# A change to a kernel

A Trainium2 kernel in raw Bass. Each change is traced through the code before it is run; then its result is given, and at the end why.

## The inputs

From the reference program:

~~~python
D_MODEL = 1024
BATCH = 1
SEQ = 1024
DEPTH = 1
DEC_BATCH = 8
DEC_SEQ = 1
PAST_LEN = 8192
PAGE_SIZE = 128
MIX_W = D_MODEL // 2
CHUNK = 128
A_GROUPS = 4
CONV_B = 3
POOL_WINDOWS = (2, 4, 8, 16)
POOL_CTX = 15
CONV_D = 31
N_BRANCH = 4
N_GROUPS_MOE = 4
EXPERTS_PER_GROUP = 8
N_EXPERTS = N_GROUPS_MOE * EXPERTS_PER_GROUP
TOP_K = 2
D_EXPERT = D_MODEL // 4
MOE_BLOCK = 128
EPS = 1e-6
D_IN = 2 * MIX_W + 3 * MIX_W + MIX_W + 2 * MIX_W + N_BRANCH * D_MODEL
SPLITS = (MIX_W, 2 * MIX_W, 3 * MIX_W, 4 * MIX_W, 5 * MIX_W, 6 * MIX_W, 7 * MIX_W, 8 * MIX_W)
kernel_name = 'hybrid_gmlp_conv_pool_conformer_hmoe_step'
~~~

The reference program's inputs, by name, type and shape:

~~~text
x_prompt: float32 [1, 1024, 1024]
x_sample: float32 [8, 1, 1024]
state_conv_b: float32 [1, 8, 2, 512]
state_pool: float32 [1, 8, 15, 512]
state_conv_d: float32 [1, 8, 30, 512]
c_prompt: float32 [1, 1024]
c_sample: float32 [8, 1024]
w_mod: float32 [1, 1024, 6144]
b_mod: float32 [1, 6144]
norm1_g: float32 [1, 1024]
norm2_g: float32 [1, 1024]
w_in: float32 [1, 1024, 8192]
a_ln_g: float32 [1, 512]
a_ln_b: float32 [1, 512]
a_ws: float32 [1, 4, 128, 128]
a_bs: float32 [1, 4, 128]
conv_b_w: float32 [1, 3, 512]
pool_w: float32 [1, 4, 128, 128]
pool_scale: float32 [1, 512]
conv_d_w: float32 [1, 31, 512]
conv_d_b: float32 [1, 512]
d_ln_g: float32 [1, 512]
d_ln_b: float32 [1, 512]
w_branch: float32 [1, 4, 512, 1024]
w_out: float32 [1, 1024, 1024]
w_rg: float32 [1, 1024, 4]
b_rg: float32 [1, 4]
w_re: float32 [1, 1024, 32]
b_re: float32 [1, 32]
w_eg: float32 [1, 32, 1024, 256]
w_eu: float32 [1, 32, 1024, 256]
w_ed: float32 [1, 32, 256, 1024]
final_g: float32 [1024]
~~~

## The kernel

This version passes the check below. Parts that the changes do not touch are left out, as marked.

~~~python
from contextlib import ExitStack
import numpy as np
import concourse.bass as bass
from concourse import mybir
F32 = mybir.dt.float32
F32R = mybir.dt.float32r
I32 = mybir.dt.int32
U32 = mybir.dt.uint32
ALU = mybir.AluOpType
ACT = mybir.ActivationFunctionType
AXX = mybir.AxisListType.X
P = 128
D = 1024
KD = D // P
LP = 1024
NS = 8
T = LP + NS
NT = 3
TT = T // NT
# ... lines 20 to 22 left out
CD = 31
# ... lines 24 to 26 left out
TILES = LP // P + 1
NE = 32
NG = 4
FE = 256
BLOCKS = 50
# ... lines 32 to 34 left out
WB = 4
YB = 6
EW = GUW + 2 * D
GLW = CD - 1 + T
SW = T + 32
MIX_PAIRS = {"D": 4, "A": 2, "B": 6, "C": 2}
N_GROUPS = 2 * (sum(MIX_PAIRS.values()) + 4 * KD)
# ... lines 42 to 46 left out
    at, where = 0, {}
# ... lines 48 to 57 left out
def early_columns():
    at, where = 0, {}
# ... lines 60 to 64 left out
ECOLS, _ = early_columns()
EARLY_LOADED = ECOLS["vs"][0]
def routing_columns():
    at, where = 0, {}
    for name, n in (("tri", P), ("iota", NE), ("thr", TILES), ("blocks", BLOCKS), ("after", BLOCKS), ("places", P),
                    ("pair", NPAIR), ("sign", NPAIR),
                    ("tokens", TILES), ("br", NG + NE), ("wr", KD * (NG + NE))):
        where[name] = (at, at + n)
# ... lines 73 to 79 stand in the diff
    def link(self, ins):
        ins.then_inc(self.sem, 1)
        self.n = self.n + 1
        self.eng.wait_ge(self.sem, self.n)
    def loop(self, i, first, per):
        self.base, self.first, self.per = self.n, first, per
# ... lines 86 to 88 left out
def evacuated(q):
    n = (6 if q % 2 == 0 else 4) + q // 2
    if q >= Q0["C"]:
        n += min(2, (q - Q0["C"]) // 2)
        if q % 2:
            n += min(2, (q - Q0["C"] + 1) // 2)
    return n
def build(nc, A, O):
    ctx = ExitStack()
    with ctx:
        def sem(name):
            return ctx.enter_context(nc.semaphore(name))
        def tensor(name, shape, dtype=F32, where=ctx):
            return where.enter_context(nc.sbuf_tensor(name, shape, dtype))
        sm = tensor("sm", [P, SMALL])
        wts = tensor("wts", [P, 2, TILES])
        slots = tensor("slots", [P, 2 * TILES], I32)
        block_e = tensor("block_e", [P, BLOCKS + 2], I32)
        table = tensor("table", [P, BLOCKS], I32)
        with ExitStack() as c3:
            we = tensor("we", [P, WB, EW], F32, c3)
            xg = tensor("xg", [P, 2, D], F32, c3)
# ... lines 111 to 116 left out
            g2r = tensor("g2r", [P, 2, D], F32, c3)
            fg = tensor("fg", [P, D], F32, c3)
            x1 = tensor("x1", [P, YB, D], F32, c3)
            cs = tensor("cs", [P, 8], F32, c3)
        def area(name, width, *holders):
            out = []
            for tensors in holders:
                with ExitStack() as held:
# ... lines 125 to 145 stand in the diff
        ps = ctx.enter_context(nc.psum_tensor("ps", [P, 8, 512], F32))
        def c(name):
# ... lines 148 to 151 left out
            return m[:, a:b]
        h2T = turn[:, 0:D].rearrange("p (k n) -> p k n", k=KD)
# ... lines 154 to 160 stand in the diff
        modT = c("modT").rearrange("p (n v) -> p n v", n=16)
        mod_rows = [S[:, at:at + 512] for at in (SW, SW + 512, 2 * SW + 512)]
        xT = G[:, 0:KD * T].rearrange("p (k t) -> p k t", k=KD)
# ... lines 164 to 232 left out
        grp = sem("grp")
        evac = [sem("evac0"), sem("evac1")]
# ... lines 235 to 246 left out
        dve_step = sem("dve_step")
        stored = sem("stored")
        tails_b = sem("tails_b")
# ... lines 250 to 256 stand in the diff
        r3_in = sem("r3_in")
        rows_in = sem("rows_in")
        xt_in = [sem("xt_in0"), sem("xt_in1")]
        o_prod = sem("o_prod")
        o_read = sem("o_read")
        x1_done = sem("x1_done")
        x1_out = [sem("x1_out0"), sem("x1_out1")]
        x1_sq = sem("x1_sq")
        x1_var = sem("x1_var")
        x1_rstd = sem("x1_rstd")
        h2_done = sem("h2_done")
        h2_out = [sem("h2_out0"), sem("h2_out1")]
        h2_turned = sem("h2_turned")
        h2T_done = sem("h2T_done")
        logit_prod = sem("logit_prod")
        logit_read = sem("logit_read")
# ... lines 273 to 279 stand in the diff
        table_done = sem("table_done")
        idx_done = sem("idx_done")
        xg_in = [sem("xg_in0"), sem("xg_in1")]
# ... lines 283 to 290 left out
        hmT_done = sem("hmT_done")
        y_prod = sem("y_prod")
# ... lines 293 to 299 stand in the diff
        c_sq_in, c_sq = sem("c_sq_in"), sem("c_sq")
        c_var, c_rstd = sem("c_var"), sem("c_rstd")
        c_normed, c_done = sem("c_normed"), sem("c_done")
        out_st = [sem("out_st%d" % j) for j in range(YB)]
        y12 = we[:, :, :].rearrange("p a n -> p (a n)").rearrange("p (t c n) -> p t c n", c=2, n=D)
        modd = nc.dram_tensor("mod_scratch", (2, P, 512), F32).ap()
        x1d = nc.dram_tensor("x1_scratch", (T, D), F32).ap()
        h2d = nc.dram_tensor("h2_scratch", (T, D), F32).ap()
# ... lines 308 to 322 stand in the diff
            halves = slice(2 * (vec % 2), 2 * (vec % 2) + 2)
            two_ = lambda ap: ap.rearrange("p (a n) -> p a n", a=2)
            if dst is not None:
                sp.dma_start(two_(dst), by_vector[vec // 2, 0, halves, :].partition_broadcast(P)).then_inc(done, 16)
            if dst_s is not None:
                sp.dma_start(two_(dst_s), by_vector[vec // 2, 1:NV, halves, :]).then_inc(done, 16)
        def pooled_in(ch):
            return 2 if ch % 2 == 0 else 1
        block = ctx.enter_context(nc.Block())
        @block.sync
        def _(sp):
            sp.dma_start(sm[:, 0:LOADED], A["small"]).then_inc(small_in, 16)
            def load_slab(j):
                sp.dma_start(slab[j], A["w_mod"][j]).then_inc(slab_in[j if j < 8 else j % 4], 16)
# ... lines 337 to 363 left out
            for name in ("D", "A", "gA", "B", "gB", "C", "gC", "gD"):
# ... lines 365 to 381 left out
                if name == "D":
                    sp.wait_ge(v_done, TILES)
                    sp.dma_start(O["v_s"], e("vs")[0:NS, :]).then_inc(stored, 16)
                if name == "gA":
                    sp.wait_ge(evac[1], evacuated(9))
                    sp.dma_start(O["tail_d"], gl[:, :, LP:LP + CD - 1 + NS]).then_inc(stored, 16)
            sp.wait_ge(tails_b, 1)
# ... lines 389 to 434 stand in the diff
            sp.wait_ge(h2_out[1], 16 * 4)
            def load_experts(b, place, wait):
                ex = sp.value_load(block_e[0:1, bass.ds(b, 1)], min_val=0, max_val=NE - 1)
                if wait:
                    sp.wait_ge(gu_prod, b - 3)
                sp.dma_start(we[:, place, 0:GUW], A["w_exp"][bass.ds(ex, 1), :, 0:GUW].rearrange("o p n -> (o p) n")
                             ).then_inc(we_in[place], 16)
                if wait:
                    sp.wait_ge(y_prod, b - 3)
# ... lines 444 to 451 stand in the diff
            with sp.Fori(0, NPAIR // 2 - 1) as j:
                for pair in range(2):
                    with sp.If(2 * j + pair + 2 < rest + 1):
# ... lines 455 to 462 stand in the diff
                send(sp, t)
                if t >= 1 and t + YB - 1 < TILES:
                    sp.wait_ge(out_st[t - 1], 16)
                    load_x1(sp, t + YB - 1)
            for j in range(YB):
                sp.wait_ge(out_st[j], 16 * (2 if j + YB < TILES else 1))
            sp.wait_ge(stored, 16 * 7)
        @block.tensor
        def _(pe):
            pe.wait_ge(small_in, 16)
            def mod_slab(j):
                pe.wait_ge(slab_in[j if j < 8 else j % 4], 16 if j < 8 else 16 * (j // 4))
                k = j % KD
                for q in range(4):
                    mmi = pe.matmul(ps[32 * q:32 * q + 32, 7 if j // KD == 2 else 6, :], cT[:, k, :],
# ... lines 478 to 582 left out
            group(Q0["gC"], 0, evacuated(Q0["gC"]), h3h, h3l, KD)
            pool_mix(3)
            pe.wait_ge(y_done, 3 * KW)
# ... lines 586 to 621 stand in the diff
                    mmi = pe.matmul(ps[0:n, 6, 0:36], h2T[:, k, 0:n], r("wr").rearrange("p (k n) -> p k n", k=KD)[:, k, :],
# ... lines 623 to 651 stand in the diff
            pe.wait_ge(blocks_done, 2)
            rest = pe.value_load(block_e[0:1, BLOCKS:BLOCKS + 1], min_val=0, max_val=NPAIR - 1)
            odd = pe.value_load(block_e[0:1, BLOCKS + 1:BLOCKS + 2], min_val=0, max_val=1)
            def turn(i, s, first=False):
                b = 2 * i + s
                pe.wait_ge(xg_in[s], 16 * (i + 1))
                if not first:
                    pe.wait_ge(xgT_done, b)
                for k in range(KD):
                    mmi = pe.transpose(ps[:, k // 4, (k % 4) * P:(k % 4 + 1) * P], xg[:, s, k * P:(k + 1) * P], ident)
                mmi.then_inc(turned, 1)
            def turn_hidden(b):
                pe.wait_ge(hm_done, b + 1)
                for f in range(2):
                    mmi = pe.transpose(ps[:, 4, f * P:(f + 1) * P], hm[:, f * P:(f + 1) * P], ident)
# ... lines 667 to 708 left out
        def _(act):
# ... lines 710 to 818 left out
            def silus():
                for ch in range(KW):
                    act.wait_ge(ln_norm, ch + 1)
                    act.activation(dc[:, ch, :], dc[:, ch, :], ACT.Silu, bias=c("dlb")[:, ch:ch + 1],
                                   scale=c("dlg")[:, ch:ch + 1]).then_inc(ln_y, 1)
            gates("gC", silus)
            act.wait_ge(ln_y, KW)
            act.wait_ge(grp, Q0["gD"])
            for ch in range(KW):
                act.activation(yh[:, ch, :], dc[:, ch, :], ACT.Copy).then_inc(ln_y, 1)
            gates("gD")
            act.wait_ge(grp, N_GROUPS - 1)
# ... lines 831 to 846 stand in the diff
                act.activation(h2T[:, :, 0:n].rearrange("p (a k) n -> p a k n", a=2),
# ... lines 848 to 866 stand in the diff
            rest = act.value_load(block_e[0:1, BLOCKS:BLOCKS + 1], min_val=0, max_val=NPAIR - 1)
# ... lines 868 to 893 left out
            store(2 * rest + 1, 1)
# ... lines 895 to 915 stand in the diff
                    x = x1[0:n, (t - 1) % YB, :]
                    act.activation(x, x, ACT.Copy, scale=cs[0:n, v:v + 1]).then_inc(c_normed, 1)
        @block.gpsimd
        def _(pool):
# ... lines 920 to 933 left out
            def split_lo(pr, s, wait=True):
                pool.wait_ge(raw_in, 16 * (pr + 1))
                pool.wait_ge(hi_done, 2 * pr + s + 1)
                if wait:
                    pool.wait_ge(grp, 2 * pr + s - 1)
# ... lines 939 to 944 left out
            with pool.Fori(1, N_GROUPS // 2) as i:
                for s in range(2):
# ... lines 947 to 953 stand in the diff
            pool.wait_ge(h2_out[1], 16 * 4)
            def gather(i, s, used=True):
# ... lines 956 to 960 left out
                pool.sem_inc(gathers, 1)
                pool.indirect_dma_start(
                    xg[:, s, :], None, h2d, bass.IndirectOffsetOnAxis(ap=idx[:, s:s + 1].bitcast(U32), axis=0)
                ).then_inc(xg_in[s], 16)
# ... lines 965 to 967 left out
            pool.wait_ge(blocks_done, 2)
# ... lines 969 to 973 left out
            pool.wait_ge(y_out[0], 16 * rest + 16)
# ... lines 975 to 990 stand in the diff
        def _(dve):
            steps = Steps(dve, dve_step)
            link = steps.link
            SUB, ADD, MUL = ALU.subtract, ALU.add, ALU.mult
            tt, ts, stt, cp = dve.tensor_tensor, dve.tensor_scalar, dve.scalar_tensor_tensor, dve.tensor_copy
# ... lines 996 to 1003 left out
            ts(st[0:NS, TILES - 1:TILES], ps[0:NS, 0, TILES - 1:TILES], 1.0 / D, EPS, MUL, ADD).then_inc(evac[0], 1)
# ... lines 1005 to 1168 left out
            X = PC + LP
            for ch in range(KW):
# ... lines 1171 to 1197 left out
                if ch == 1:
                    dve.wait_ge(ln_prod, 2 * KW)
                    ts(three(ln_row(1)), pset(1), 1.0 / W, EPS, MUL, ADD).then_inc(evac[1], 1)
                    dve.wait_ge(evac[1], evacuated(q + 2))
# ... lines 1202 to 1204 left out
            def normalise():
                dve.wait_ge(ln_mean, KW)
                dve.wait_ge(ln_rstd, 2)
                for ch in range(KW):
                    tt(dc[:, ch, :], dc[:, ch, :], ln_row(1), MUL).then_inc(ln_norm, 1)
            gates("gC", between=normalise)
            for ch in range(KW):
                dve.wait_ge(ln_y, KW + ch + 1)
                tt(yl[:, ch, :], dc[:, ch, :], yh[:, ch, :].bitcast(F32), SUB).then_inc(y_done, 1)
# ... lines 1214 to 1255 stand in the diff
                link(cp(z[:, 56:57], zi[:, 0:1]))
                ts(z[:, 142:143], z[:, 48:49], -1.0, None, MUL).then_inc(gexp_in, 1)
                link(ts(z[:, 116:120], r("iota")[0:n, 0:NG], z[:, 56:57], None, ALU.is_equal))
                link(tt(z[:, 64:96].rearrange("p (g e) -> p g e", g=NG), z[:, 4:36].rearrange("p (g e) -> p g e", g=NG),
                        z[:, 116:120].unsqueeze(2).to_broadcast([n, NG, 8]), MUL))
                link(dve.tensor_reduce(z[:, 96:104], z[:, 64:96].rearrange("p (g e) -> p e g", g=NG), AXX, ADD))
                link(dve.max(z[:, 104:112], z[:, 96:104]))
                link(dve.max_index(zi[:, 8:16], z[:, 104:112], z[:, 96:104]))
                tt(z[:, 144:145], z[:, 105:106], z[:, 104:105], SUB).then_inc(eexp_in, 1)
                link(cp(z[:, 112:114], zi[:, 8:10]))
# ... lines 1266 to 1283 stand in the diff
                    r("thr").unsqueeze(1).to_broadcast([P, NE, TILES]), ALU.is_gt))
            link(dve.tensor_reduce(nb, big, AXX, ADD))
            link(dve.tensor_tensor_scan(end, ones[:, 0:NE], nb, 0.0, MUL, ADD))
            link(ts(cmp_[:, 0:NE], end, r("tokens")[:, 0:1], None, ALU.is_le))
# ... lines 1288 to 1314 stand in the diff
            link(dve.tensor_reduce(rt[:, BE + 1:BE + 2], cmp_[:, 0:NPAIR], AXX, ADD))
            link(ts(block_e[:, BLOCKS:BLOCKS + 1], rt[:, BE + 1:BE + 2], -1.0, None, ADD))
# ... lines 1317 to 1323 stand in the diff
            def hidden(b, s):
                dve.wait_ge(silu_done, b + 1)
# ... lines 1326 to 1329 left out
            def copy_y(b, i, s, used=True):
# ... lines 1331 to 1333 left out
                cp(two(yb[:, s, :]), ps[:, 5:7, :]).then_inc(y_copied, 1)
# ... lines 1335 to 1344 left out
            with dve.Fori(2, NPAIR) as i:
                with dve.If(i < rest + 1):
# ... lines 1347 to 1350 left out
                    hidden(2 * i + 1, 1)
# ... lines 1352 to 1369 stand in the diff
                link(ts(rstd, total, 1.0 / D, EPS, MUL, ADD))
# ... lines 1371 to 1401 left out
    mod_const = np.zeros((4, 32, 4, 512), f)
# ... lines 1403 to 1406 left out
        ident=eye, ones=np.ones((P, P), f), cT=cT, cbw=np.moveaxis(chan(a["conv_b_w"][0], KW), 2, 1), cdw=chan(a["conv_d_w"][0], KW),
# ... lines 1408 to 1414 left out
    def cols(first, n=P):
# ... lines 1416 to 1418 left out
    for ch in range(KW):
        order += [gg + ch * P, ga + ch * P]
    order += [u + ch * P for ch in range(KW)]
    for ch in range(KW):
# ... lines 1423 to 1430 left out
    routing = np.zeros((P, R3W), f)
# ... lines 1432 to 1437 left out
    tokens = np.arange(P)[:, None] + P * np.arange(TILES)[None, :]
# ... lines 1439 to 1446 left out
        mod_const=mod_const.reshape(P, -1), w_mix=w_mix, w_gate=w_gate,
        w_out=kmaj(a["w_out"][0]), x_tok=x, routing=routing,
# ... lines 1449 to 1454 left out
    A = {k: nc.dram_tensor(k, v.shape, mybir.dt.from_np(v.dtype), kind="ExternalInput").ap() for k, v in arrays.items()}
# ... lines 1456 to 1466 left out
~~~

## The check

Each version is built for the chip and then run in the instruction-level simulator with its race detector on. The run must end, and the outputs must be finite and agree with the reference within bounds. A version can fail by a data race, a semaphore race, a deadlock, NaN or inf, wrong values, a read of memory that it has not written, or a refusal by the build. The simulator fills memory that was never written with NaN and refuses most reads of bytes that still belong to an earlier tile.

## Change 1, to the kernel above

~~~diff
--- before.py
+++ after.py
@@ -73,7 +73,7 @@
         at += n
     return where, at
 R3, R3W = routing_columns()
-BE = 150
+BE = 148
 class Steps:
     def __init__(self, eng, sem):
         self.eng, self.sem, self.n = eng, sem, 0
@@ -125,21 +125,24 @@
                     out += [tensor(*t, held) for t in tensors]
             tensor(name, [P, width])
             return out
-        h_area, h_hi, h_lo, wo_hi, wo_lo = area(
+        h_area, h_hi, h_lo, wo_hi, wo_lo, _, wo_f32 = area(
             "area_h", 2 * KD * T, [("h_f32_area", [P, 2, KD * T], F32)],
             [("h_hi", [P, KD, T], F32R), ("h_lo", [P, KD, T], F32R)],
-            [("wo_hi", [P, KD, D], F32R), ("wo_lo", [P, KD, D], F32R)])
-        y_hi, y_lo, xt, h2, turn, MK, rt, ri, r3 = area(
+            [("wo_hi", [P, KD, D], F32R), ("wo_lo", [P, KD, D], F32R)],
+            [("below_wo_f32", [P, KD, D], F32), ("wo_f32", [P, KD, D], F32)])
+        y_hi, y_lo, xt, h2, turn, MK, rt, ri, r3, in_place_end, ranked = area(
             "area_y", 2 * KW * T, [("y_hi", [P, KW * T], F32R), ("y_lo", [P, KW * T], F32R)],
             [("xt", [P, 2, D], F32), ("h2", [P, 2, D], F32), ("turn", [P, 2 * D], F32),
-             ("MK", [P, 3, TILES * NE], F32), ("rt", [P, 160], F32), ("ri", [P, 16], U32), ("r3", [P, R3W], F32)])
-        raw = tensor("raw", [P, 2, KD * P])
-        _, mod_const, w_hi, w_lo, rows = area(
+             ("MK", [P, 3, TILES * NE], F32), ("rt", [P, 152], F32), ("ri", [P, 16], U32), ("r3", [P, R3W], F32),
+             ("in_place_end", [P, 2, P], F32R), ("ranked", [P, 4 * TILES], F32)])
+        raw, in_place_most = area(
+            "area_raw", 2 * KD * P, [("raw", [P, 2, KD * P], F32)], [("in_place_most", [P, 2 * TILES - 2, P], F32R)])
+        _, mod_const, w_hi, w_lo, rows, before = area(
             "area_w", 4 * KD * P, [("below_mod_const", [P, 2 * KD * P], F32), ("mod_rows_const", [P, 4, 512], F32)],
-            [("w_hi", [P, 2, KD, P], F32R), ("w_lo", [P, 2, KD, P], F32R)], [("rows", [P, 3, D], F32)])
-        G, m_hi, in_place, in_block = area(
+            [("w_hi", [P, 2, KD, P], F32R), ("w_lo", [P, 2, KD, P], F32R)], [("rows", [P, 3, D], F32), ("before", [P, TILES + 1, NE], F32)])
+        G, m_hi, in_block = area(
             "area_G", KW * GLW + KW * T, [("G", [P, KW * GLW + KW * T], F32)], [("m_hi", [P, KD, T], F32R)],
-            [("in_place", [P, 2 * TILES, P], F32R), ("in_block", [P, 2 * TILES, BLOCKS], F32R)])
+            [("in_block", [P, 2 * TILES, BLOCKS], F32R)])
         S = tensor("S", [P, 3 * SW])
         zeros = tensor("zeros", [P, 512])
         m, m_lo = area("area_m", KD * T, [("m", [P, KD * T], F32)], [("m_lo", [P, KD, T], F32R)])
@@ -154,7 +157,11 @@
         sq = turn[:, D:2 * D]
         cmp_ = turn[:, 0:BLOCKS * NE]
         rows_s = S[:, 0:3 * D].rearrange("p (j n) -> p j n", j=3)
-        wo_raw = [raw[:, 0, :], raw[:, 1, :], S[:, 2 * SW:2 * SW + D]]
+        wo_raw = [raw[:, 0, :], raw[:, 1, :]] + [wo_f32[:, k, :] for k in range(2, KD)]
+        def in_place(j):
+            return in_place_most[:, j, :] if j < 2 * TILES - 2 else in_place_end[:, j - 2 * TILES + 2, :]
+        rsel = ranked[:, 0:2 * TILES].rearrange("p (c t) -> p c t", c=2)
+        qsel = ranked[:, 2 * TILES:4 * TILES].rearrange("p (c t) -> p c t", c=2)
         h_f = h_area[:, 1, :].rearrange("p (k t) -> p k t", k=KD)
         ident, ones = c("ident"), c("ones")
         cT = c("cT").rearrange("p (k v) -> p k v", k=KD)
@@ -250,7 +257,7 @@
         tails_p = sem("tails_p")
         m_ready = sem("m_ready")
         m_hi_done, m_lo_done = sem("m_hi_done"), sem("m_lo_done")
-        wo_in = [sem("wo_in%d" % j) for j in range(3)]
+        wo_in = [sem("wo_in%d" % j) for j in range(4)]
         wo_hi_done = sem("wo_hi_done")
         wo_lo_done = [sem("wo_lo_even"), sem("wo_lo_odd")]
         rows_s_in = sem("rows_s_in")
@@ -273,7 +280,7 @@
         gexp_in, gexp_done = sem("gexp_in"), sem("gexp_done")
         eexp_in, eexp_done = sem("eexp_in"), sem("eexp_done")
         mask_done = sem("mask_done")
-        rank_prod = sem("rank_prod")
+        rank_tile, rank_read = sem("rank_tile"), sem("rank_read")
         expert_in, expert_prod = sem("expert_in"), sem("expert_prod")
         blocks_done = sem("blocks_done")
         hot_done, table_prod = sem("hot_done"), sem("table_prod")
@@ -293,7 +300,7 @@
         y_copied = sem("y_copied")
         y_out = [sem("y_out0"), sem("y_out1")]
         gathers = sem("gathers")
-        fg_in, g2_in = sem("fg_in"), sem("g2_in")
+        fg_g2_in = sem("fg_g2_in")
         y12_in = [sem("y12_in%d" % j) for j in range(TILES)]
         x1_in = [sem("x1_in%d" % j) for j in range(YB)]
         y1_scaled = sem("y1_scaled")
@@ -308,15 +315,18 @@
         yd = nc.dram_tensor("y_scratch", (BLOCKS * P, D), F32).ap()
         def tile_rows(t):
             return (t * P, P) if t < TILES - 1 else (LP, NS)
+        ORDER = [TILES - 1] + list(range(TILES - 1))
+        def pos_rows(p):
+            return tile_rows(ORDER[p])
         def r(name):
             a, b = R3[name]
             return r3[:, a:b]
         def send(sp, t):
-            at, n = tile_rows(t)
+            at, n = pos_rows(t)
             sp.wait_ge(c_done, t + 1)
             sp.dma_start(O["y"][at:at + n, :], x1[0:n, t % YB, :]).then_inc(out_st[t % YB], 16)
         def load_x1(sp, t):
-            at, n = tile_rows(t)
+            at, n = pos_rows(t)
             sp.dma_start(x1[0:n, t % YB, :], x1d[at:at + n, :]).then_inc(x1_in[t % YB], 16)
         def load_rows(sp, dst, dst_s, vec, done):
             by_vector = modd.rearrange("s (j v) n -> s v j n", v=32)
@@ -389,46 +399,38 @@
             sp.dma_start(O["tail_b"], tail_b).then_inc(stored, 16)
             sp.wait_ge(tails_p, 1)
             sp.dma_start(O["tail_p"], tail_p).then_inc(stored, 16)
-            def load_wo(k):
-                if k >= 3:
-                    for a in range(2):
-                        sp.wait_ge(wo_lo_done[a], (k - 1 - a) // 2)
-                sp.dma_start(wo_raw[k % 3], A["w_out"][:, k, :]).then_inc(wo_in[k % 3], 16)
-            def load_x(t):
-                at, n = tile_rows(t)
-                sp.dma_start(xt[0:n, t % 2, :], A["x_tok"][at:at + n, :]).then_inc(xt_in[t % 2], 16)
+            def load_x(p):
+                at, n = pos_rows(p)
+                sp.dma_start(xt[0:n, p % 2, :], A["x_tok"][at:at + n, :]).then_inc(xt_in[p % 2], 16)
             sp.wait_ge(hi_done, N_GROUPS)
             sp.wait_ge(lo_done, N_GROUPS)
-            for k in range(3):
-                load_wo(k)
+            for k in range(2):
+                sp.dma_start(wo_raw[k], A["w_out"][:, k, :]).then_inc(wo_in[k], 16)
+            sp.wait_ge(grp, N_GROUPS - 1)
+            for k in (2, 5):
+                sp.dma_start(wo_f32[:, k:k + 3, :], A["w_out"][:, k:k + 3, :]).then_inc(wo_in[2 + k // 5], 16)
             sp.wait_ge(grp, N_GROUPS)
             sp.wait_ge(mod_stored, 32)
             vectors = (0, 2, 1)
             load_x(0)
-            for k in range(3, KD):
-                if k < 6:
-                    load_rows(sp, rows[:, k - 3, :], None, vectors[k - 3], rows_in)
-                load_wo(k)
             load_x(1)
-            sp.dma_start(r3[:, :], A["routing"]).then_inc(r3_in, 16)
-            sp.wait_ge(wo_lo_done[0], KD // 2)
-            sp.wait_ge(wo_lo_done[1], KD // 2)
-            sp.wait_ge(m_lo_done, KD)
+            for j, vec in enumerate(vectors):
+                load_rows(sp, rows[:, j, :], None, vec, rows_in)
+            sp.wait_ge(m_ready, KD)
             for j, vec in enumerate(vectors):
                 load_rows(sp, None, rows_s[0:NS, j, :], vec, rows_s_in)
-            for t in range(TILES):
-                at, n = tile_rows(t)
-                sp.wait_ge(x1_done, t + 1)
-                sp.dma_start(x1d[at:at + n, :], xt[0:n, t % 2, :]).then_inc(x1_out[t % 2], 16)
-                sp.wait_ge(h2_done, t + 1)
-                sp.dma_start(h2d[at:at + n, :], h2[0:n, t % 2, :]).then_inc(h2_out[t % 2], 16)
-                if t + 2 < TILES:
-                    sp.wait_ge(x1_out[t % 2], 16 * (t // 2 + 1))
-                    n2 = tile_rows(t + 2)[1]
-                    sp.dma_start(xt[0:n2, t % 2, :], A["x_tok"][(t + 2) * P:(t + 2) * P + n2, :]
-                                 ).then_inc(xt_in[t % 2], 16)
+            sp.dma_start(r3[:, :], A["routing"]).then_inc(r3_in, 16)
+            for p in range(TILES):
+                at, n = pos_rows(p)
+                sp.wait_ge(x1_done, p + 1)
+                sp.dma_start(x1d[at:at + n, :], xt[0:n, p % 2, :]).then_inc(x1_out[p % 2], 16)
+                sp.wait_ge(h2_done, p + 1)
+                sp.dma_start(h2d[at:at + n, :], h2[0:n, p % 2, :]).then_inc(h2_out[p % 2], 16)
+                if p + 2 < TILES:
+                    sp.wait_ge(x1_out[p % 2], 16 * (p // 2 + 1))
+                    load_x(p + 2)
             sp.wait_ge(blocks_done, 1)
-            sp.wait_ge(rank_prod, 1)
+            sp.wait_ge(rank_tile, TILES)
             sp.wait_ge(x1_out[0], 16 * 5)
             sp.wait_ge(x1_out[1], 16 * 4)
             sp.wait_ge(h2_out[0], 16 * 5)
@@ -444,8 +446,10 @@
                 sp.dma_start(we[:, place, GUW:], A["w_exp"][bass.ds(ex, 1), :, GUW:].rearrange("o p n -> (o p) n")
                              ).then_inc(wd_in[place], 16)
             for b in range(WB):
-                if b == 2:
-                    sp.wait_ge(gathers, 2)
+                if b == 1:
+                    sp.wait_ge(xg_in[0], 16)
+                elif b == 2:
+                    sp.wait_ge(xg_in[1], 16)
                     sp.wait_ge(blocks_done, 2)
                 load_experts(b, b, False)
             rest = sp.value_load(block_e[0:1, BLOCKS:BLOCKS + 1], min_val=0, max_val=NPAIR - 1)
@@ -455,8 +459,8 @@
                         for s in range(2):
                             load_experts(4 * j + 4 + 2 * pair + s, 2 * pair + s, True)
             sp.wait_ge(y_zero, 16 * 2 * (BLOCKS - MIN_BLOCKS))
-            load_rows(sp, g2r[:, 0, :], g2r[0:NS, 1, :], 3, g2_in)
-            sp.dma_start(fg[:, :], A["final_g"]).then_inc(fg_in, 16)
+            load_rows(sp, g2r[:, 0, :], g2r[0:NS, 1, :], 3, fg_g2_in)
+            sp.dma_start(fg[:, :], A["final_g"]).then_inc(fg_g2_in, 16)
             for t in range(YB):
                 load_x1(sp, t)
             for t in range(TILES):
@@ -586,36 +590,29 @@
             group(Q0["gC"] + 1, 1, evacuated(Q0["gC"] + 1), yh3, yl3, KW)
             pairs_of("gC", 1)
             pairs_of("gD")
-            def project(t):
-                at, n = tile_rows(t)
-                b = 2 * (t % 2)
-                if t < 2:
-                    pe.wait_ge(evac[t], evacuated(N_GROUPS - 2 + t) + 1)
-                else:
-                    pe.wait_ge(o_read, t - 1)
-                for k in range(KD):
-                    if t == 0:
-                        pe.wait_ge(wo_lo_done[k % 2], k // 2 + 1)
-                        pe.wait_ge(m_lo_done, k + 1)
+            def project(p, ks, bank):
+                at, n = pos_rows(p)
+                for k in ks:
                     for x, (l, w) in enumerate(((m_hi, wo_hi), (m_hi, wo_lo), (m_lo, wo_hi))):
                         for a in range(2):
-                            mmi = pe.matmul(ps[0:n, b + a, :], l[:, k, at:at + n], w[:, k, a * 512:(a + 1) * 512],
+                            mmi = pe.matmul(ps[0:n, bank + a, :], l[:, k, at:at + n], w[:, k, a * 512:(a + 1) * 512],
                                             start=(k == 0 and x == 0), stop=(k == KD - 1 and x == 2))
-                mmi.then_inc(o_prod, 1)
-            def turn_h2(t):
-                at, n = tile_rows(t)
-                pe.wait_ge(h2_done, t + 1)
-                if t:
-                    pe.wait_ge(h2T_done, t)
+                if KD - 1 in ks:
+                    mmi.then_inc(o_prod, 1)
+            def turn_h2(p):
+                n = pos_rows(p)[1]
+                pe.wait_ge(h2_done, p + 1)
+                if p:
+                    pe.wait_ge(h2T_done, p)
                 for k in range(KD):
                     mmi = pe.transpose(ps[:, 4 + k // 4, (k % 4) * P:(k % 4) * P + n],
-                                       h2[0:n, t % 2, k * P:(k + 1) * P], ident[0:n, 0:n])
+                                       h2[0:n, p % 2, k * P:(k + 1) * P], ident[0:n, 0:n])
                 mmi.then_inc(h2_turned, 1)
-            def logits(t):
-                at, n = tile_rows(t)
-                pe.wait_ge(h2T_done, t + 1)
-                if t:
-                    pe.wait_ge(logit_read, t)
+            def logits(p):
+                n = pos_rows(p)[1]
+                pe.wait_ge(h2T_done, p + 1)
+                if p:
+                    pe.wait_ge(logit_read, p)
                 else:
                     pe.wait_ge(r3_in, 16)
                 for k in range(KD):
@@ -623,29 +620,62 @@
                                     start=(k == 0), stop=(k == KD - 1))
                 mmi.then_inc(logit_prod, 1)
             MS = MK[:, 2, :].rearrange("p (t e) -> p t e", t=TILES)
-            def ranks(t):
-                pe.wait_ge(mask_done, min(t + 1, TILES))
-                for u in range(min(t + 1, TILES)):
-                    mmi = pe.matmul(ps[:, 7, t * NE:(t + 1) * NE], r("tri") if u == t else ones, MS[:, u, :],
-                                    start=(u == 0), stop=(u == min(t, TILES - 1)))
-                return mmi
-            for t in range(TILES + 2):
-                if t < TILES:
-                    project(t)
-                if t > 1:
-                    logits(t - 2)
-                if 0 < t <= TILES:
-                    turn_h2(t - 1)
-                if t > 2:
-                    ranks(t - 3)
-            ranks(TILES - 1)
-            ranks(TILES).then_inc(rank_prod, 1)
+            def ranks(p):
+                t = ORDER[p]
+                pe.wait_ge(mask_done, p + 1)
+                pe.matmul(ps[:, 7, t * NE:(t + 1) * NE], r("tri"), MS[:, t, :], start=True, stop=False)
+                return pe.matmul(ps[:, 7, t * NE:(t + 1) * NE], ones, before[:, p, :], start=False, stop=True)
+            def ranks_alone(p):
+                if p:
+                    pe.wait_ge(rank_read, p)
+                ranks(p).then_inc(rank_tile, 1)
+            pe.wait_ge(evac[0], evacuated(N_GROUPS - 2) + 1)
+            for k in range(KD):
+                pe.wait_ge(wo_lo_done[k % 2], k // 2 + 1)
+                pe.wait_ge(m_lo_done, k + 1)
+                project(0, (k,), 6)
+                project(1, (k,), 0)
+            for p in range(2, TILES):
+                if p == 2:
+                    pe.wait_ge(evac[1], evacuated(N_GROUPS - 1) + 1)
+                else:
+                    pe.wait_ge(o_read, p - 1)
+                bank = 2 * ((p + 1) % 2)
+                if p == 2:
+                    project(p, range(0, 6), bank)
+                    turn_h2(0)
+                    project(p, range(6, KD), bank)
+                    logits(0)
+                elif p == 3:
+                    project(p, range(0, 1), bank)
+                    turn_h2(1)
+                    project(p, range(1, 4), bank)
+                    logits(1)
+                    project(p, range(4, 6), bank)
+                    turn_h2(2)
+                    project(p, range(6, KD), bank)
+                    logits(2)
+                    ranks_alone(0)
+                else:
+                    project(p, range(0, 3), bank)
+                    ranks_alone(p - 3)
+                    project(p, range(3, 6), bank)
+                    turn_h2(p - 1)
+                    project(p, range(6, KD), bank)
+                    logits(p - 1)
+            turn_h2(TILES - 1)
+            logits(TILES - 1)
+            pe.wait_ge(rank_read, TILES - 3)
+            for p in range(TILES - 3, TILES):
+                ranks(p)
+            pe.matmul(ps[:, 7, TILES * NE:(TILES + 1) * NE], ones, before[:, TILES, :], start=True, stop=True
+                      ).then_inc(rank_tile, 3)
             pe.wait_ge(expert_in, 1)
             pe.matmul(ps[:, 5, 0:BLOCKS], rt[:, BE:BE + 1].to_broadcast([P, P]), ident[:, 0:BLOCKS], start=True, stop=True
                       ).then_inc(expert_prod, 1)
             pe.wait_ge(hot_done, 1)
             for j in range(2 * TILES):
-                mmi = pe.matmul(ps[:, 6, 0:BLOCKS], in_place[:, j, :], in_block[:, j, :],
+                mmi = pe.matmul(ps[:, 6, 0:BLOCKS], in_place(j), in_block[:, j, :],
                                 start=(j == 0), stop=(j == 2 * TILES - 1))
             mmi.then_inc(table_prod, 1)
             pe.wait_ge(table_done, 1)
@@ -831,16 +861,16 @@
             for k in range(KD):
                 if k == 2:
                     merged_hi(KD - 1)
-                act.wait_ge(wo_in[k % 3], 16 * (k // 3 + 1))
-                act.activation(wo_hi[:, k, :], wo_raw[k % 3], ACT.Copy).then_inc(wo_hi_done, 1)
+                act.wait_ge(wo_in[k if k < 2 else 2 + k // 5], 16)
+                act.activation(wo_hi[:, k, :], wo_raw[k], ACT.Copy).then_inc(wo_hi_done, 1)
             def normalise(t):
-                n, s = tile_rows(t)[1], t % 2
+                n, s = pos_rows(t)[1], t % 2
                 act.wait_ge(x1_done, t + 1)
                 act.activation(sq[0:n, :], xt[0:n, s, :], ACT.Square, accum_out=rt[0:n, 140:141]).then_inc(x1_sq, 1)
                 act.wait_ge(x1_var, t + 1)
                 act.activation(rt[0:n, 141:142], rt[0:n, 141:142], ACT.Sqrt).then_inc(x1_rstd, 1)
             def h2_columns(t):
-                n = tile_rows(t)[1]
+                n = pos_rows(t)[1]
                 act.wait_ge(h2_turned, t + 1)
                 if t:
                     act.wait_ge(logit_prod, t)
@@ -848,19 +878,25 @@
                                ps[:, 4:6, :].rearrange("p a (k n) -> p a k n", k=4)[:, :, :, 0:n], ACT.Copy
                                ).then_inc(h2T_done, 1)
             def exponentials(t):
-                n = tile_rows(t)[1]
+                n = pos_rows(t)[1]
                 act.wait_ge(gexp_in, t + 1)
                 act.activation(rt[0:n, 60:64], rt[0:n, 0:4], ACT.Exp, bias=rt[0:n, 142:143],
                                accum_out=rt[0:n, 143:144]).then_inc(gexp_done, 1)
                 act.wait_ge(eexp_in, t + 1)
                 act.activation(rt[0:n, 145:146], rt[0:n, 144:145], ACT.Exp).then_inc(eexp_done, 1)
-            for t in range(TILES + 2):
-                if t < TILES:
-                    normalise(t)
-                if 0 < t <= TILES:
-                    h2_columns(t - 1)
-                if t > 1:
-                    exponentials(t - 2)
+            normalise(0)
+            normalise(1)
+            h2_columns(0)
+            normalise(2)
+            h2_columns(1)
+            exponentials(0)
+            exponentials(1)
+            h2_columns(2)
+            for p in range(3, TILES):
+                normalise(p)
+                exponentials(p - 1)
+                h2_columns(p)
+            exponentials(TILES - 1)
             act.wait_ge(table_done, 1)
             act.wait_ge(blocks_done, 2)
             act.wait_ge(y_zero, 16 * 2 * (BLOCKS - MIN_BLOCKS))
@@ -895,21 +931,21 @@
             act.wait_ge(y_out[0], 16 * rest + 16)
             act.wait_ge(y_out[1], 16 * rest + 16)
             def scale_y1(t):
-                n = tile_rows(t)[1]
+                n = pos_rows(t)[1]
                 act.wait_ge(y12_in[t], 32)
-                act.activation(y12[0:n, t, 0, :], y12[0:n, t, 0, :], ACT.Copy, scale=wts[0:n, 0, t:t + 1]
+                act.activation(y12[0:n, t, 0, :], y12[0:n, t, 0, :], ACT.Copy, scale=wts[0:n, 0, ORDER[t]:ORDER[t] + 1]
                                ).then_inc(y1_scaled, 1)
             scale_y1(0)
             for t in range(TILES + 1):
                 if t + 1 < TILES:
                     scale_y1(t + 1)
                 if t < TILES:
-                    n, j = tile_rows(t)[1], t % YB
+                    n, j = pos_rows(t)[1], t % YB
                     act.wait_ge(c_sq_in, t + 1)
                     act.activation(y12[0:n, t, 0, :], x1[0:n, j, :], ACT.Square, accum_out=cs[0:n, 2 * (t % 2):2 * (t % 2) + 1]
                                    ).then_inc(c_sq, 1)
                 if t:
-                    n, v = tile_rows(t - 1)[1], 2 * ((t - 1) % 2) + 1
+                    n, v = pos_rows(t - 1)[1], 2 * ((t - 1) % 2) + 1
                     act.wait_ge(c_var, t)
                     act.activation(cs[0:n, v:v + 1], cs[0:n, v:v + 1], ACT.Sqrt).then_inc(c_rstd, 1)
                     act.wait_ge(c_rstd, t)
@@ -947,7 +983,7 @@
                     split_lo(i, s)
             for k in range(0, KD, 2):
                 pool.wait_ge(wo_hi_done, k + 1)
-                pool.tensor_tensor(wo_lo[:, k, :], wo_raw[k % 3], wo_hi[:, k, :].bitcast(F32), ALU.subtract
+                pool.tensor_tensor(wo_lo[:, k, :], wo_raw[k], wo_hi[:, k, :].bitcast(F32), ALU.subtract
                                    ).then_inc(wo_lo_done[0], 1)
             pool.wait_ge(table_done, 1)
             pool.wait_ge(h2_out[0], 16 * 5)
@@ -975,16 +1011,16 @@
             pool.wait_ge(y_out[1], 16 * rest + 16)
             pool.sem_inc(gathers, 1)
             for t in range(TILES):
-                n = tile_rows(t)[1]
+                n = pos_rows(t)[1]
                 for ch in range(2):
-                    j = ch * TILES + t
+                    j = ch * TILES + ORDER[t]
                     pool.indirect_dma_start(
                         y12[0:n, t, ch, :], None, yd,
                         bass.IndirectOffsetOnAxis(ap=slots[0:n, j:j + 1].bitcast(U32), axis=0)
                     ).then_inc(y12_in[t], 16)
-            pool.wait_ge(fg_in, 16)
+            pool.wait_ge(fg_g2_in, 48)
             for t in range(TILES):
-                n, x = tile_rows(t)[1], x1[0:tile_rows(t)[1], t % YB, :]
+                n, x = pos_rows(t)[1], x1[0:pos_rows(t)[1], t % YB, :]
                 pool.wait_ge(c_normed, t + 1)
                 pool.tensor_tensor(x, x, fg[0:n, :], ALU.mult).then_inc(c_done, 1)
         @block.vector
@@ -1214,42 +1250,68 @@
             gates("gD")
             for k in range(1, KD, 2):
                 dve.wait_ge(wo_hi_done, k + 1)
-                tt(wo_lo[:, k, :], wo_raw[k % 3], wo_hi[:, k, :].bitcast(F32), SUB).then_inc(wo_lo_done[1], 1)
+                tt(wo_lo[:, k, :], wo_raw[k], wo_hi[:, k, :].bitcast(F32), SUB).then_inc(wo_lo_done[1], 1)
             dve.wait_ge(rows_in, 16 * 3)
+            dve.wait_ge(rows_s_in, 16 * 3)
             dve.wait_ge(r3_in, 16)
             M1, M2, MS = (MK[:, j, :].rearrange("p (t e) -> p t e", t=TILES) for j in range(3))
+            M12 = MK[:, 0:2, :].rearrange("p c (t e) -> p c t e", t=TILES)
             link(dve.memset(MK[:, :, (TILES - 1) * NE:], 0.0))
             link(dve.memset(slots[:, :], 0))
             link(dve.memset(rt[:, 40:48], -3.0e38))
+            link(dve.memset(before[:, 0, :], 0.0))
             two = lambda ap: ap.rearrange("p (a n) -> p a n", a=2)
-            def residual(t):
-                n, s = tile_rows(t)[1], t % 2
-                R = rows if t < TILES - 1 else rows_s
-                if t == TILES - 1:
-                    dve.wait_ge(rows_s_in, 16 * 3)
+            def residual(p, bank):
+                n, s = pos_rows(p)[1], p % 2
+                R = rows if p else rows_s
+                dve.wait_ge(o_prod, p + 1)
+                if p >= 2:
+                    dve.wait_ge(h2_out[s], 16 * (p // 2))
+                    dve.wait_ge(h2_turned, p - 1)
+                tt(two(h2[0:n, s, :]), ps[0:n, bank:bank + 2, :], two(R[0:n, 0, :]), MUL).then_inc(o_read, 1)
+                dve.wait_ge(o_read, p + 1)
+                dve.wait_ge(xt_in[s], 16 * (p // 2 + 1))
+                tt(xt[0:n, s, :], h2[0:n, s, :], xt[0:n, s, :], ADD).then_inc(x1_done, 1)
+            def modulated(p):
+                n, s = pos_rows(p)[1], p % 2
+                R = rows if p else rows_s
                 z = rt[0:n, :]
-                dve.wait_ge(o_prod, t + 1)
-                if t >= 2:
-                    dve.wait_ge(h2_out[s], 16 * (t // 2))
-                    dve.wait_ge(h2_turned, t - 1)
-                tt(two(h2[0:n, s, :]), ps[0:n, 2 * s:2 * s + 2, :], two(R[0:n, 0, :]), MUL).then_inc(o_read, 1)
-                dve.wait_ge(o_read, t + 1)
-                dve.wait_ge(xt_in[s], 16 * (t // 2 + 1))
-                tt(xt[0:n, s, :], h2[0:n, s, :], xt[0:n, s, :], ADD).then_inc(x1_done, 1)
-                dve.wait_ge(x1_sq, t + 1)
-                dve.wait_ge(x1_done, t + 1)
+                dve.wait_ge(x1_sq, p + 1)
+                dve.wait_ge(x1_done, p + 1)
                 link(ts(z[:, 141:142], z[:, 140:141], 1.0 / D, EPS, MUL, ADD))
                 dve.reciprocal(z[:, 141:142], z[:, 141:142]).then_inc(x1_var, 1)
-                dve.wait_ge(x1_rstd, t + 1)
+                dve.wait_ge(x1_rstd, p + 1)
                 link(stt(h2[0:n, s, :], xt[0:n, s, :], z[:, 141:142], R[0:n, 1, :], MUL, MUL))
                 tt(h2[0:n, s, :], h2[0:n, s, :], R[0:n, 2, :], ADD).then_inc(h2_done, 1)
-            def route(t):
-                n = tile_rows(t)[1]
+            def places(t0, nt, inc):
+                at = slice(t0, t0 + nt)
+                scr, over = (rt[:, 64:128], rt[:, 0:18]) if nt == 1 else (turn[:, 0:2 * nt * NE], turn[:, 256:256 + 18 * nt])
+                scr = scr.rearrange("p (c t e) -> p c t e", c=2, t=nt)
+                over = over.rearrange("p (c t j) -> p c t j", c=2, t=nt)
+                place = rt[:, 18:18 + 2 * nt].rearrange("p (c t) -> p c t", c=2)
+                rank = ps[:, 7, t0 * NE:(t0 + nt) * NE].rearrange("p (t e) -> p t e", t=nt)
+                one = tt(scr, M12[:, :, at, :], rank.unsqueeze(1).to_broadcast([P, 2, nt, NE]), MUL)
+                if inc:
+                    one.then_inc(rank_read, 1)
+                    dve.wait_ge(rank_read, inc)
+                else:
+                    link(one)
+                link(dve.tensor_reduce(rsel[:, :, at], scr, AXX, ADD))
+                link(tt(over, rsel[:, :, at].unsqueeze(3).to_broadcast([P, 2, nt, 9]),
+                        r("thr").unsqueeze(1).unsqueeze(1).to_broadcast([P, 2, nt, 9]), ALU.is_ge))
+                link(dve.tensor_reduce(qsel[:, :, at], over, AXX, ADD))
+                link(stt(place, rsel[:, :, at], 1.0 / P, qsel[:, :, at], MUL, SUB))
+                for ch in range(2):
+                    for t in range(t0, t0 + nt):
+                        link(ts(in_place(ch * TILES + t), r("places"), place[:, ch, t - t0:t - t0 + 1], r("tokens")[:, t:t + 1],
+                                ALU.is_equal, MUL))
+            def route(p):
+                n, t = pos_rows(p)[1], ORDER[p]
                 z = rt[0:n, :]
                 zi = ri[0:n, :]
-                dve.wait_ge(logit_prod, t + 1)
+                dve.wait_ge(logit_prod, p + 1)
                 tt(z[:, 0:36], ps[0:n, 6, 0:36], r("br")[0:n], ADD).then_inc(logit_read, 1)
-                dve.wait_ge(logit_read, t + 1)
+                dve.wait_ge(logit_read, p + 1)
                 link(cp(z[:, 40:44], z[:, 0:4]))
                 link(dve.max(z[:, 48:56], z[:, 40:48]))
                 link(dve.max_index(zi[:, 0:8], z[:, 48:56], z[:, 40:48]))
@@ -1266,18 +1328,29 @@
                 link(stt(z[:, 114:116], z[:, 56:57].to_broadcast([n, 2]), 8.0, z[:, 112:114], MUL, ADD))
                 link(ts(M1[0:n, t, :], r("iota")[0:n], z[:, 114:115], None, ALU.is_equal))
                 link(ts(M2[0:n, t, :], r("iota")[0:n], z[:, 115:116], None, ALU.is_equal))
-                tt(MS[0:n, t, :], M1[0:n, t, :], M2[0:n, t, :], ADD).then_inc(mask_done, 1)
-                dve.wait_ge(gexp_done, t + 1)
-                dve.wait_ge(eexp_done, t + 1)
+                link(tt(MS[0:n, t, :], M1[0:n, t, :], M2[0:n, t, :], ADD))
+                tt(before[:, p + 1, :], before[:, p, :], MS[:, t, :], ADD).then_inc(mask_done, 1)
+                dve.wait_ge(gexp_done, p + 1)
+                dve.wait_ge(eexp_done, p + 1)
                 link(ts(z[:, 146:147], z[:, 145:146], 1.0, z[:, 143:144], ADD, MUL))
                 link(dve.reciprocal(wts[0:n, 0, t:t + 1], z[:, 146:147]))
                 link(tt(wts[0:n, 1, t:t + 1], wts[0:n, 0, t:t + 1], z[:, 145:146], MUL))
-            for t in range(TILES + 2):
-                if t < TILES:
-                    residual(t)
-                if t > 1:
-                    route(t - 2)
-            dve.wait_ge(rank_prod, 1)
+            residual(0, 6)
+            modulated(0)
+            residual(1, 0)
+            modulated(1)
+            residual(2, 2)
+            modulated(2)
+            route(0)
+            route(1)
+            for p in range(3, TILES):
+                residual(p, 2 * ((p + 1) % 2))
+                dve.wait_ge(rank_tile, p - 2)
+                places(ORDER[p - 3], 1, p - 2)
+                modulated(p)
+                route(p - 1)
+            route(TILES - 1)
+            dve.wait_ge(rank_tile, TILES)
             nb, end, base, expert = rt[:, 32:64], rt[:, 64:96], rt[:, 96:128], rt[:, BE:BE + 1]
             big = cmp_[:, 0:NE * TILES].rearrange("p (e j) -> p e j", e=NE)
             link(tt(big, ps[:, 7, TILES * NE:(TILES + 1) * NE].unsqueeze(2).to_broadcast([P, NE, TILES]),
@@ -1288,27 +1361,17 @@
             link(dve.tensor_reduce(expert, cmp_[:, 0:NE], AXX, ADD))
             ts(expert, expert, float(NE - 1), None, ALU.min).then_inc(expert_in, 1)
             link(tt(base, end, nb, SUB))
-            rank = cmp_[:, 0:TILES * NE].rearrange("p (t e) -> p t e", t=TILES)
-            link(stt(rank, ps[:, 7, 0:TILES * NE].rearrange("p (t e) -> p t e", t=TILES), 1.0 / P,
-                     base.unsqueeze(1).to_broadcast([P, TILES, NE]), MUL, ADD))
+            places(ORDER[TILES - 3], 3, 0)
             dve.wait_ge(expert_prod, 1)
             cp(block_e[:, 0:BLOCKS], ps[:, 5, 0:BLOCKS]).then_inc(blocks_done, 1)
-            M12 = MK[:, 0:2, :].rearrange("p c (t e) -> p c t e", t=TILES)
-            link(tt(M12, M12, rank.unsqueeze(1).to_broadcast([P, 2, TILES, NE]), MUL))
-            slot, place, block = (rt[:, at:at + 2 * TILES] for at in (128, 0, 32))
-            link(dve.tensor_reduce(slot, MK[:, 0:2, :].rearrange("p c (t e) -> p (c t) e", t=TILES), AXX, ADD))
+            based = cmp_[:, 0:2 * TILES * NE].rearrange("p (c t e) -> p c t e", c=2, t=TILES)
+            first, block = (rt[:, at:at + 2 * TILES] for at in (0, 32))
+            link(tt(based, M12, base.unsqueeze(1).unsqueeze(1).to_broadcast([P, 2, TILES, NE]), MUL))
+            link(dve.tensor_reduce(first, cmp_[:, 0:2 * TILES * NE].rearrange("p (j e) -> p j e", e=NE), AXX, ADD))
+            link(tt(block, first, ranked[:, 2 * TILES:4 * TILES], ADD))
             hot = [P, 2 * TILES, BLOCKS]
-            link(tt(in_block[:, :, :], slot.unsqueeze(2).to_broadcast(hot), r("blocks").unsqueeze(1).to_broadcast(hot),
-                    ALU.is_ge))
-            link(dve.tensor_reduce(block, in_block[:, :, :].bitcast(F32), AXX, ADD))
-            link(tt(place, slot, block, SUB))
-            link(tt(in_block[:, :, :], block.unsqueeze(2).to_broadcast(hot), r("after").unsqueeze(1).to_broadcast(hot),
-                    ALU.is_equal))
-            tok = r("tokens").unsqueeze(1).unsqueeze(3).to_broadcast([P, 2, TILES, BLOCKS])
-            by_choice = in_block[:, :, :].rearrange("p (c t) b -> p c t b", c=2)
-            link(tt(by_choice, by_choice.bitcast(F32), tok, MUL))
-            tt(in_place[:, :, :], place.unsqueeze(2).to_broadcast([P, 2 * TILES, P]),
-               r("places").unsqueeze(1).to_broadcast([P, 2 * TILES, P]), ALU.is_equal).then_inc(hot_done, 1)
+            tt(in_block[:, :, :], block.unsqueeze(2).to_broadcast(hot), r("after").unsqueeze(1).to_broadcast(hot),
+               ALU.is_equal).then_inc(hot_done, 1)
             dve.wait_ge(table_prod, 1)
             cp(table[:, :], ps[:, 6, 0:BLOCKS]).then_inc(table_done, 1)
             link(ts(cmp_[:, 0:NPAIR], r("pair"), end[:, NE - 1:NE], None, ALU.is_lt))
@@ -1317,7 +1380,7 @@
             link(tt(cmp_[:, 0:NPAIR], cmp_[:, 0:NPAIR], r("sign"), MUL))
             link(dve.tensor_reduce(rt[:, BE + 2:BE + 3], cmp_[:, 0:NPAIR], AXX, ADD))
             link(cp(block_e[:, BLOCKS + 1:BLOCKS + 2], rt[:, BE + 2:BE + 3]))
-            ts(slots[:, :], slot, float(P), None, MUL).then_inc(blocks_done, 1)
+            stt(slots[:, :], first, float(P), ranked[:, 0:2 * TILES], MUL, ADD).then_inc(blocks_done, 1)
             dve.wait_ge(table_done, 1)
             dve.wait_ge(blocks_done, 2)
             rest = dve.value_load(block_e[0:1, BLOCKS:BLOCKS + 1], min_val=0, max_val=NPAIR - 1)
@@ -1352,18 +1415,18 @@
                     copy_y(2 * i, i, 0)
             hidden_columns(2 * rest + 1)
             copy_y(2 * rest + 1, rest, 1)
-            dve.wait_ge(g2_in, 32)
+            dve.wait_ge(fg_g2_in, 48)
             def combine(t):
-                n, j = tile_rows(t)[1], t % YB
+                n, j = pos_rows(t)[1], t % YB
                 a, b_, x = y12[0:n, t, 0, :], y12[0:n, t, 1, :], x1[0:n, j, :]
                 dve.wait_ge(y1_scaled, t + 1)
                 dve.wait_ge(y12_in[t], 32)
-                link(stt(b_, b_, wts[0:n, 1, t:t + 1], a, MUL, ADD))
-                link(tt(b_, b_, g2r[0:n, 0 if t < TILES - 1 else 1, :], MUL))
+                link(stt(b_, b_, wts[0:n, 1, ORDER[t]:ORDER[t] + 1], a, MUL, ADD))
+                link(tt(b_, b_, g2r[0:n, 0 if t else 1, :], MUL))
                 dve.wait_ge(x1_in[j], 16 * (t // YB + 1))
                 tt(x, x, b_, ADD).then_inc(c_sq_in, 1)
             def last_norm(t):
-                n = tile_rows(t)[1]
+                n = pos_rows(t)[1]
                 total, rstd = (cs[0:n, 2 * (t % 2) + a:2 * (t % 2) + a + 1] for a in range(2))
                 dve.wait_ge(c_sq_in, t + 1)
                 dve.wait_ge(c_sq, t + 1)
~~~

### Trace

1. Hunks in order.
- `BE` 150→148.
- `area_h` gains `wo_f32`. `area_y` has `rt` 152 wide and gains `in_place_end` and `ranked`. `raw` becomes an area shared with `in_place_most`. `before` joins `rows`. `in_place` leaves `area_G`.
- `wo_raw` has 8 entries; `in_place(j)`, `rsel`, `qsel` are new.
- Semaphores: `wo_in` ×4, `rank_tile`/`rank_read`, `fg_g2_in`.
- `ORDER`/`pos_rows`: the 8-row tile goes first.
- Sync: new loads of w_out, rows and r3; expert loads wait on `xg_in`.
- PE: projections 0 and 1 interleaved in banks 6,7 and 0,1; new `ranks`.
- ACT, Pool, DVE: reordered; `places`, new slot arithmetic, combine by `ORDER`.

2. wo loads. `wo_f32` starts at word 8192 of area_h, exactly on `wo_lo`, and ends at 16384 ≤ 16512. Does the subtract clobber its source? `wo_lo[:, k, :]` and `wo_raw[k]` are the same bytes for k≥2, an elementwise in-place operation. k=2..4 wait `wo_in[2]`, k=5..7 wait `wo_in[3]`, 16 each, matching `2 + k // 5` for k=2 and 5. The DMA waits `grp >= N_GROUPS - 1`. The printed gC pair has its even group on `h3h, h3l` and its odd group on `yh3, yl3`; if gD follows, the last group does not read h. ACT's `wo_hi` writes use the same threshold.

3. PSUM. Project(0) uses 6,7, project(1) 0,1, project(2) 2,3, project(3) 0,1. PE at p=3 waits `o_read >= 2`, so residual(1) has read 0,1; p=4 waits 3. Logits(0) in bank 6 follows `h2T_done` 1, which follows `h2_done` 1 and so `o_read` 1. Ranks(0) in bank 7 comes later still. Each rank is start then accumulate, back to back, so the bank-wide bit clear harms no open group. `rank_read` keeps the next rank off bank 7 while DVE reads it.

4. Does the new order deadlock? At p=3, logits(1) needs `h2T_done` 2. ACT has normalise(2) first, which needs residual(2) and `o_prod` 3, already issued. It also needs `logit_read` 1, from route(0) after modulated(2). Route(0) needs exponentials(0), after h2_columns(1), whose transpose precedes logits(1). Logits(2) needs route(1) and h2_columns(2), whose inputs are issued. At p=4, ranks_alone(1) waits `rank_read` 1 from places at DVE p=3, which needs `rank_tile` 1. At p=8, logits(7) needs `logit_read` 7. After the loop `rank_read` is 6 = TILES-3, and `rank_tile` is 6+3 = 9. No cycle.

5. Scratch. Places with nt=1 uses `rt` 0:20 and 64:128. Route has waited `gexp_done` and `eexp_done`, so ACT no longer reads 0:4. The -3e38 cells 40:48 are untouched. Normalise's 140:142 are disjoint. `before[:, p+1]` is read by the next route with several linked DVE operations between, and each `link` waits for its own increment. MS rows ≥8 of tile 8 are zeroed.

6. Arithmetic. The sum of `cnt > thr` gives the block count, so thr starts at 0 and q is floor(rank/128)+1. Place is rank/128−q, and block is base+q. The old slot and block agree if `blocks` starts at 0; that line is left out. Slots: first·128+rsel equals the old (base+rank/128)·128. The token factor moves from `in_block` to `in_place`, leaving the product unchanged. Loop places cover positions 0..5 and the final call tiles 5,6,7. The values hold.

7. Space in area_y, in words: xt, h2, turn 6144; MK 864; rt 152; ri 16. R3W with NPAIR 24 is 128+32+9+50+50+128+24+24+9+36+288 = 778. Sum 7954; `in_place_end` 256 gives 8210; `ranked` 36 gives 8246, or 8252 with r3 rounded to 32 bytes. The width is 8256. It fits, so `area_raw` is not entered. `before` ends at 3392 of 4096.

8. Who else owns these addresses? `we`, `xg` and the rest of `c3` are allocated after `table`; `c3` closes and the areas start at the same base. GUW is left out; 8 k-tiles of gate and up at FE 256 give 4096, so EW = 6144 and `we` covers words 0..24576. `xg[:, 0, :]` is then 24576..25600. area_h takes 0..16512, area_y 16512..24768. The last 192 words of area_y therefore lie under `xg` slot 0. The old list ended at 6144+864+160+16+778 = 7962, below 8064, entirely under `we`. The new `ranked` starts at 8210 (or 8216), absolute about 24724..24764, that is columns about 148..188 of `xg[:, 0, :]`.

9. Is every read of `ranked` before the first gather? The table matmuls read `in_place_end` and `in_place_most` (also under xg), but finish before `table_prod` and so `table_done`. `qsel` is read before `hot_done`. The last line is `stt(slots[:, :], first, float(P), ranked[:, 0:2 * TILES], MUL, ADD).then_inc(blocks_done, 1)`, after `cp(table...).then_inc(table_done, 1)` and several linked operations. Pool waits `table_done` 1 and h2_out, defines `gather`, and only afterwards has `pool.wait_ge(blocks_done, 2)`. The calls are in left-out lines, but sync waits `xg_in[0]`, then `xg_in[1]` and `blocks_done` 2, which fits first gathers not held by blocks_done.

10. Does anything else order them? `table_done` precedes the `stt`. The `h2_out` waits concern stores completed earlier. The printed part of gather has no blocks_done wait. So the indirect DMA into `xg[:, 0, :]` can write while DVE still reads rsel. Previously `slot` lived in `rt`, under `we` slot 3, protected by sync's `blocks_done` 2 wait. A left-out wait inside gather, or an index made by DVE after the slots, would be an escape.

11. Remaining: `we` slot 1 (6144..12288) lies in area_h, free once projections end. Slots 2 and 3 follow `blocks_done` 2. `fg_g2_in` totals 32+16 = 48, and both waiters wait 48. The wts and slots columns use `ORDER[t]`. These close.

12. Ranking: values, PSUM and counts close. The open fault is `ranked` under `xg` slot 0, read by the final slots operation with no printed order against the first gather's write. The forecast is a data race in SBUF, with the left-out gather calls as the remaining doubt.

Verdict before the run: it fails with a data race (chance of passing: 23 in 100).

### Result

The version failed with a data race.

~~~text
RaceCondition: Single-core race (core 0)
READ(ranked) without proper synchronization with prior op WRITE(xg) that updates xg_in0 to 16, but this READ only waited on xg_in0 >= 0. The prior op is SDMA packets on SWDGE queue 0 (qPoolDynamic) engines 0,1,2,3,4,5,6,7,8,9,10,11,12,13,14,15 (#0 on engine 0).
Prior Instruction I-4544 :  PL DMACopy out=[dt.float32@xg_set:[[2048, 128], [1, 1024]]] in=[dt.float32@h2_scratch_set:[[1024, 1032], [1, 1024]], dt.uint32@idx_set:[[2, 128], [1, 1]], R[Pool_last_index_4542]] queue=qPoolDynamic mode=Copy oob_is_err=True cce_op=AluOpType.bypass single_packet=False ant_dge_precooked=False  update:S[xg_in0]+=16
Current Instruction I-6348 : DVE TensorScalarPtr wait:S[dve_step]>=509 out=[dt.int32@slots_set:[[18, 128], [1, 18]]] in=[dt.float32@rt_set:[[152, 128], [1, 18]], 128, dt.float32@ranked_set:[[36, 128], [1, 18]]] op0=AluOpType.mult reverse0=False op1=AluOpType.add reverse1=False apply_transpose=False is_tensor_scalar_addr=False is_scalar_tensor_tensor=True is_tensor_tensor_scan=False negate_second_output=False  update:S[blocks_done]++1
~~~

## Trying a fix

Steps 8 to 10 found this fault. I-4544, the gather that updates `xg_in0`, writes `xg`; I-6348, the `slots` operation, reads `ranked` and has waited only on `xg_in0 >= 0`. Placing `ranked` before `r3` puts it under `we` slot 3, whose load waits for `blocks_done` 2, without reordering DVE.

~~~diff
--- before.py
+++ after.py
@@ -131,9 +131,9 @@
             [("wo_hi", [P, KD, D], F32R), ("wo_lo", [P, KD, D], F32R)],
             [("below_wo_f32", [P, KD, D], F32), ("wo_f32", [P, KD, D], F32)])
-        y_hi, y_lo, xt, h2, turn, MK, rt, ri, r3, in_place_end, ranked = area(
+        y_hi, y_lo, xt, h2, turn, MK, rt, ri, ranked, r3, in_place_end = area(
             "area_y", 2 * KW * T, [("y_hi", [P, KW * T], F32R), ("y_lo", [P, KW * T], F32R)],
             [("xt", [P, 2, D], F32), ("h2", [P, 2, D], F32), ("turn", [P, 2 * D], F32),
-             ("MK", [P, 3, TILES * NE], F32), ("rt", [P, 152], F32), ("ri", [P, 16], U32), ("r3", [P, R3W], F32),
-             ("in_place_end", [P, 2, P], F32R), ("ranked", [P, 4 * TILES], F32)])
+             ("MK", [P, 3, TILES * NE], F32), ("rt", [P, 152], F32), ("ri", [P, 16], U32),
+             ("ranked", [P, 4 * TILES], F32), ("r3", [P, R3W], F32), ("in_place_end", [P, 2, P], F32R)])
         raw, in_place_most = area(
             "area_raw", 2 * KD * P, [("raw", [P, 2, KD * P], F32)], [("in_place_most", [P, 2 * TILES - 2, P], F32R)])
~~~

`ranked` now starts at word 7176 of `area_y` and `r3` ends near 8000, below the 8064 where `xg` begins. Only `in_place_end` stays under `xg`, and the PE finishes reading it before `table_done`. With 32-byte rounding the total is exactly 8256, so the area just holds it. The printed semaphore counts are unchanged. A later fault hidden by this race, in the expert or combine phase, is the main doubt; passing is likely. Chance of passing: 79 in 100.

The patched version passed the check.

The run confirms the cure: `ranked` now lies under storage whose load waits for `blocks_done` 2. Nothing of the change or its overlap is given up. The patched version was not run on a chip. The 8064 in the forecast rests on a left-out `GUW`. "Only `in_place_end` stays under `xg`" is false across the areas: `in_place_most`, in `area_raw`, lies there too, and the table matmuls also finish reading it before `table_done`.

## Why change 1 failed

The rule comes from the message and the Trainium skill: engines are ordered only by semaphores, and unsynchronised access to the same memory is a real hazard. A chip could therefore compute wrong slots; not run. Before the change, the slots operation read `slot`, a slice of `rt`, which lay under `we` slot 3. The load of that slot follows `sp.wait_ge(blocks_done, 2)`, which the slots operation itself completes.

The trace in hindsight. The forecast was right. Steps 8 to 10 decided it, and they hold. The recount agrees: 7954 + 256 = 8210, + 36 = 8246 of 8256; 24768 − 24576 = 192 words under xg slot 0; the old list ends at 7962, below 8064. Step 8 inferred `GUW`, and steps 9 and 10 rested on the left-out calls and body of `gather`. The failing run bears out both: the first gather is not held by `blocks_done` 2, and `ranked` did lie under `xg`. The patched version agrees with that layout.

To carry over. When a change adds or moves tensors in an area whose addresses another buffer uses later, add up the absolute offsets and check that semaphores order each tensor's last access before the first write to the particular buffer slot on the same addresses.
